# A change to a kernel

A Trainium2 kernel in raw Bass. Each change is traced through the code before it is run; then its result is given, and at the end why.

## The inputs

From the reference program:

~~~python
D_MODEL = 1024
BATCH = 1
SEQ = 512
DEPTH = 1
CHUNK = 64
D_MIX = D_MODEL
D_GMLP = D_MIX // 2
GMLP_GROUPS = 4
GMLP_GROUP_DIM = D_GMLP // GMLP_GROUPS
GMLP_BLOCK = 128
D_SB = D_MIX - D_GMLP
SB_HEADS = 8
SB_HEAD_DIM = D_SB // SB_HEADS
SB_QBLOCK = 128
N_EXPERTS = 64
TOP_K = 8
N_GROUPS = 8
TOPK_GROUPS = 4
D_EXPERT = D_MODEL // 4
D_SHARED = D_EXPERT
ROUTED_SCALE = 2.5
EPS = 1e-6
D_IN = 2 * D_GMLP + 3 * D_SB
kernel_name = 'hybrid_gmlp_stickbreak_moe_block'
_drawn_inputs = setup_inputs
def setup_inputs(seed: int = 0) -> dict:
    key = jax.random.key(seed)
    ks = jax.random.split(key, 24)
    n = lambda k, shape, s: jax.random.normal(k, shape, jnp.float32) * s
    L, D, E, F = DEPTH, D_MODEL, N_EXPERTS, D_EXPERT
    return {
        'x': n(ks[0], (BATCH, SEQ, D), 1.0),
        'c': n(ks[1], (BATCH, D), 1.0),
        'w_ada': n(ks[2], (L, D, 6 * D), 0.5 * D ** -0.5),
        'b_ada': n(ks[3], (L, 6 * D), 0.02),
        'g_pre_mix': 1.0 + n(ks[4], (L, D), 0.02),
        'w_in': n(ks[5], (L, D, D_IN), D ** -0.5),
        'ln_sgu_g': 1.0 + n(ks[6], (L, D_GMLP), 0.02),
        'ln_sgu_b': n(ks[7], (L, D_GMLP), 0.02),
        'w_spatial': n(ks[8], (L, GMLP_GROUPS, GMLP_BLOCK, GMLP_BLOCK), GMLP_BLOCK ** -0.5),
        'b_spatial': 1.0 + n(ks[9], (L, GMLP_GROUPS, GMLP_BLOCK), 0.1),
        'g_branch': 1.0 + n(ks[10], (L, D_MIX), 0.02),
        'w_out': n(ks[11], (L, D_MIX, D), D_MIX ** -0.5),
        'g_post_mix': 1.0 + n(ks[12], (L, D), 0.02),
        'g_pre_ffn': 1.0 + n(ks[13], (L, D), 0.02),
        'w_router': n(ks[14], (L, D, E), D ** -0.5),
        'router_bias': n(ks[15], (L, E), 0.01),
        'w_gate': n(ks[16], (L, E, D, F), D ** -0.5),
        'w_up': n(ks[17], (L, E, D, F), D ** -0.5),
        'w_down': n(ks[18], (L, E, F, D), F ** -0.5),
        'ws_gate': n(ks[19], (L, D, D_SHARED), D ** -0.5),
        'ws_up': n(ks[20], (L, D, D_SHARED), D ** -0.5),
        'ws_down': n(ks[21], (L, D_SHARED, D), D_SHARED ** -0.5),
        'g_post_ffn': 1.0 + n(ks[22], (L, D), 0.02),
    }
def setup_inputs(seed=0):
    import zlib
    import numpy as np
    out = dict(_drawn_inputs(seed))
    spreads = {}
    factors = {'g_pre_mix': 3.143,
     'ln_sgu_g': 6.824,
     'ln_sgu_b': 7.047,
     'g_branch': 4.027,
     'g_post_mix': 3.784,
     'g_post_ffn': 8.0}
    for name, (base, spread) in spreads.items():
        noise = np.random.default_rng([zlib.crc32(name.encode()), seed]).standard_normal(out[name].shape)
        drawn = base * np.exp(spread * noise) if base else spread * noise
        out[name] = __import__('jax').numpy.asarray(drawn.astype(out[name].dtype))
    for name, factor in factors.items():
        out[name] = (out[name] * factor).astype(out[name].dtype)
    return out
~~~

## The kernel

This version passes the check below. Parts that the changes do not touch are left out, as marked.

~~~python
from contextlib import ExitStack
import concourse.bass as bass
from concourse import mybir
F32 = mybir.dt.float32
F32R = mybir.dt.float32r
BF16 = mybir.dt.bfloat16
I32 = mybir.dt.int32
ALU = mybir.AluOpType
ACT = mybir.ActivationFunctionType
AX_X = mybir.AxisListType.X
P = 128
D = 1024
T = 512
TT = T // P
KD = D // P
KH = KD // 2
# ... lines 17 to 27 left out
F = 256
KF = F // P
# ... lines 30 to 32 left out
BANK = 512
OVER = TOPK * T // P
COLS = E + OVER + 6
# ... lines 36 to 43 stand in the diff
    with ExitStack() as ctx:
        def sem(name):
            return ctx.enter_context(nc.semaphore(name))
        base = 16512
        def at(name, shape, dt, off):
            return nc.alloc_sbuf_tensor_at(name, shape, dt, offset=base + off)
# ... lines 50 to 57 stand in the diff
        acc = at("acc", [P, 2, D], F32, 16 * KB)
        grow = at("grow", [P, D], F32, 24 * KB)
        lng = at("lng", [P, DG], F32, 28 * KB)
# ... lines 61 to 63 left out
        wraw = at("wraw", [P, 2, KH, 512], F32, 48 * KB)
        wphi = at("wphi", [P, 2, KH, 512], F32R, 64 * KB)
        wplo = at("wplo", [P, 2, KH, 512], F32R, 80 * KB)
# ... lines 67 to 82 left out
        wsgu = at("wsgu", [P, 2, KD, F], F32, 80 * KB)
        xs = at("xs", [P, TT, D], F32, 144 * KB)
        z1 = at("z1", [P, TT, KD, P], F32, 160 * KB)
        u_sb = at("u_sb", [P, TT, DG], F32, 128 * KB)
        v_sb = at("v_sb", [P, TT, DG], F32, 168 * KB)
# ... lines 88 to 95 stand in the diff
        junk = at("junk", [P, D], F32, 184 * KB)
        at_sb = at("at_sb", [P, 2, 1280], F32, 184 * KB)
        scores = at("scores", [P, TT, E], F32, 184 * KB)
# ... lines 99 to 117 left out
        vtab = small("vtab", [P, TT, COLS, VC], BF16)
# ... lines 119 to 130 left out
        sg = small("sg", [P, F], F32)
# ... lines 132 to 169 left out
        offs = small("offs", [P, OVER], F32)
# ... lines 171 to 177 left out
        def bank(b, n=1):
            return ps[:, b * BANK:(b + n) * BANK]
# ... lines 180 to 257 left out
        count_mm = sem("count_mm")
        ext_ok = sem("ext_ok")
        start_mm = sem("start_mm")
        selx_ok = sem("selx_ok")
        over_mm = sem("over_mm")
        over_ok = sem("over_ok")
        fill_ok = sem("fill_ok")
# ... lines 265 to 273 stand in the diff
        gather_go = sem("gather_go")
# ... lines 275 to 282 stand in the diff
        at_tr = sem("at_tr")
        actt_ok = sem("actt_ok")
        dn_mm = sem("dn_mm")
        y_ok = sem("y_ok")
        idxs_ok = sem("idxs_ok")
        scattered = [sem(f"scattered{s}") for s in range(SLOTS)]
# ... lines 289 to 313 left out
        GU_BANK = [6, 2]
# ... lines 315 to 320 left out
        def after(i, s, d):
            n = s + d
            return i + n // 2, n % 2
        def num(i, s):
            return i * 2 + s
        def pair_out(ac, A, ct):
# ... lines 327 to 329 left out
            A(sq[:, :], bank(6), ACT.Square)
            A(mixhi[1][:, ct, :], bank(6), ACT.Copy, scale=gb[:, 4 + ct:5 + ct]).then_inc(o_ev, 1)
        block = ctx.enter_context(nc.Block())
        @block.sync
        def _(sp):
            sp.dma_start(c_col[:, :], c.rearrange("(p k) -> p k", k=KD)).then_inc(c_in, 16)
            for n in range(4 * len(CHUNKS)):
                g, q = CHUNKS[n // 4], n % 4
                if n == 2:
                    for t in range(TT):
                        sp.dma_start(xs[:, t, :], x[t * P:(t + 1) * P, :]).then_inc(x_in[t], 16)
                slot, _, before = ada_slot(n)
                if before is not None:
                    sp.wait_ge(ada_used, before + 1)
                if n == 16:
                    sp.wait_ge(row_ok, 1)
                    sp.dma_start(grow[:, :], g_pre_ffn.partition_broadcast(P)).then_inc(grow_in, 16)
                if n == 21:
                    sp.wait_ge(row_ok, 2)
                    sp.dma_start(grow[:, :], g_post_ffn.partition_broadcast(P)).then_inc(grow_in, 16)
                sp.dma_start(ada[slot][:, :, :], ada_v[:, 2 * q:2 * q + 2, g * D:(g + 1) * D])\
                  .then_inc(ada_in[slot], 16)
            sp.wait_ge(proj_mm, 4 * PIECES)
            for n in range(2 * KD):
                if n >= WO_RING:
                    sp.wait_ge(wohi_ok, n - WO_RING + 1)
                    sp.wait_ge(wolo_ok, n - WO_RING + 1)
                sp.dma_start(woraw[:, n % WO_RING], wo_v[:, n // 2, (n % 2) * 512:(n % 2 + 1) * 512])\
                  .then_inc(wo_in[n % WO_RING], 16)
            def load_gate_up(e, s):
                sp.dma_start(raw[:, s, 0, :], wg_v[bass.ds(e, 1)].rearrange("e p f -> p (e f)")).then_inc(wg_in[s], 16)
                sp.dma_start(raw[:, s, 1, :], wu_v[bass.ds(e, 1)].rearrange("e p f -> p (e f)")).then_inc(wu_in[s], 16)
            def load_down(e, s):
                sp.dma_start(rawd[:, s].rearrange("p k n -> p (k n)"), wd_v[bass.ds(e, 1)].rearrange("e p f -> p (e f)"))\
                  .then_inc(wd_in[s], 16)
            for t in range(TT):
                if t == TT - 1:
                    sp.wait_ge(wo_mm, TT)
                    load_gate_up(0, 0)
                    load_gate_up(1, 1)
                sp.wait_ge(h2_ok, t + 1)
# ... lines 371 to 390 stand in the diff
            sp.wait_ge(over_ok, 1)
            m = sp.value_load(npair[0:1, 0:1], min_val=0, max_val=OVER // 2)
            with sp.If(m > 0):
                with sp.Fori(E // 2, m + E // 2) as i:
                    for s in range(SLOTS):
                        e = sp.value_load(eid[0:1, bass.ds(num(i, s), 1)], min_val=0, max_val=E - 1)
                        e_down = sp.value_load(eid[0:1, bass.ds(num(i - 1, s), 1)], min_val=0, max_val=E - 1)
                        refill(i, s, e, e_down)
            for s in range(SLOTS):
                e_down = sp.value_load(eid[0:1, bass.ds(m * 2 + (E - 2 + s), 1)], min_val=0, max_val=E - 1)
                sp.wait_ge(dn_mm, m * 2 + (E - 3 + s))
                load_down(e_down, s)
            for s in range(SLOTS):
                sp.wait_ge(scattered[s], m * 16 + 16 * (E // 2))
            for t in range(TT):
                for g in range(2):
                    sp.dma_start(yall[:, t, 4 * g:4 * g + 4], y_v[t][:, 4 * g:4 * g + 4]).then_inc(y_in[2 * t + g], 16)
            for t in range(TT):
                sp.wait_ge(out_ok, t + 1)
                sp.dma_start(out[t * P:(t + 1) * P, :], xs[:, t, :]).then_inc(out_done, 16)
            sp.wait_ge(out_done, 16 * TT)
        @block.gpsimd
        def _(gp):
# ... lines 414 to 436 left out
            gp.sem_inc(const_ok, 1)
            for i in range(PIECES + 1):
                if i < PIECES:
# ... lines 440 to 446 left out
                    gp.dma_start(wraw[:, i % 2], win_v[:, KH * h:KH * (h + 1), COLG[g]:COLG[g] + 512])\
                      .then_inc(win_in[i % 2], 16)
                if i >= 1:
                    j = i - 1
                    gp.wait_ge(wphi_ok, j + 1)
                    gp.tensor_tensor(wplo[:, j % 2, KH // 2:], wraw[:, j % 2, KH // 2:],
                                     wphi[:, j % 2, KH // 2:].bitcast(F32), ALU.subtract).then_inc(wplo_pool, 1)
# ... lines 454 to 459 left out
            for j in range(2 * KD):
                gp.wait_ge(wohi_ok, j + 1)
                cols = slice((j % 2) * 512, (j % 2 + 1) * 512)
                gp.tensor_tensor(wolo[:, j // 2, cols], woraw[:, j % WO_RING], wohi[:, j // 2, cols].bitcast(F32),
                                 ALU.subtract).then_inc(wolo_ok, 1)
# ... lines 465 to 472 left out
            then(gp.memset(vtab[:, :, :, :], 0.0))
            for t in range(TT):
                then(gp.iota(vtab[:, t, :, 0], [[0, COLS]], base=(TT - 1 - t) * P, channel_multiplier=0,
                             allow_small_or_imprecise_dtypes=True))
                then(gp.iota(vtab[:, t, :, 1], [[0, COLS]], base=P, channel_multiplier=-1,
                             allow_small_or_imprecise_dtypes=True))
            gp.sem_inc(const_ok, 1)
            def gather(i, s):
                gp.wait_ge(idx_ok, num(i, s) + 1)
                if not (isinstance(i, int) and i == 0):
                    gp.wait_ge(ht_tr, num(i, s) - 1)
                gp.sem_inc(gather_go, 1)
                gp.indirect_dma_start(out=hg[s][:, :, :].rearrange("p k q -> p (k q)"), out_offset=None,
                                      in_=h_rows, in_offset=bass.IndirectOffsetOnAxis(ap=idxg[s][:, 0:1], axis=0),
                                      bounds_check=last_row, oob_is_err=False).then_inc(gathered[s], 16)
            def scatter(i, s):
                gp.wait_ge(y_ok, num(i, s) + 1)
                gp.wait_ge(idxs_ok, num(i, s) + 1)
                gp.sem_inc(scatter_go, 1)
# ... lines 492 to 516 stand in the diff
            gather(0, 1)
            gather(1, 0)
            step_pool(0, 1, late=False)
            step_pool(1, 0, late=False)
            gp.wait_ge(over_ok, 1)
            n = gp.value_load(nover[0:1, 0:1], min_val=0, max_val=OVER)
            with gp.If(n > 0):
                with gp.Fori(0, n) as j:
                    e = gp.value_load(eid[0:1, bass.ds(j + E, 1)], min_val=0, max_val=E - 1)
                    gp.tensor_tensor(posb[:, :, bass.ds(j + E, 1)].rearrange("p t b -> p (t b)"),
                                     posb[:, :, bass.ds(e, 1)].rearrange("p t b -> p (t b)"),
                                     offs[:, bass.ds(j, 1)].to_broadcast([P, TT]), ALU.add)
                    gp.tensor_copy(vtab[:, :, bass.ds(j + E, 1), :].rearrange("p t b v -> p t (b v)"),
                                   vtab[:, :, bass.ds(e, 1), :].rearrange("p t b v -> p t (b v)"))
            gp.sem_inc(fill_ok, 1)
            step_pool(1, 1)
            m = gp.value_load(npair[0:1, 0:1], min_val=0, max_val=OVER // 2)
            with gp.Fori(2, E // 2) as i:
                for s in range(SLOTS):
                    step_pool(i, s)
            with gp.If(m > 0):
                with gp.Fori(E // 2, m + E // 2) as i:
                    for s in range(SLOTS):
# ... lines 540 to 543 left out
            for t in range(TT):
                gp.wait_ge(y_in[2 * t + 1], 16)
                then(gp.tensor_tensor(yall[:, t, 4], yall[:, t, 4], yall[:, t, 5], ALU.add))
                gp.tensor_tensor(yall[:, t, 4], yall[:, t, 4], yall[:, t, 6], ALU.add).then_inc(ypool_ok, 1)
        @block.scalar
        def _(ac):
            A = nc.scalar.activation
# ... lines 551 to 567 left out
            A(sc_col[:, :], c_col[:, :], ACT.Silu).then_inc(sc_ok, 1)
            roots = [0]
            def take_root(st, c0=0, c1=TT):
                roots[0] += 1
                ac.wait_ge(var_ok, roots[0])
                A(root[:, st, c0:c1], var[:, st, c0:c1], ACT.Sqrt).then_inc(root_ok, 1)
            for t in range(TT):
                ac.wait_ge(x_in[t], 16)
                ins = A(junk[:, :], xs[:, t, :], ACT.Square, accum_out=stat[:, ST_X, t:t + 1])
# ... lines 577 to 579 left out
            for t in range(TT):
                A(z1[:, t].rearrange("p k q -> p q k"), xs[:, t, :].rearrange("p (q k) -> p q k", k=KD),
                  ACT.Copy, scale=rs[:, ST_X, t:t + 1]).then_inc(z_ok, 1)
            def piece_high(i):
# ... lines 584 to 586 left out
                A(wphi[:, i % 2], wraw[:, i % 2], ACT.Copy).then_inc(wphi_ok, 1)
# ... lines 588 to 611 left out
            def gated_out(k):
                ac.wait_ge(og_tr, k + 1)
                A(mixhi[0][:, k, :], bank(4 + k % 2), ACT.Copy, scale=gb[:, k:k + 1]).then_inc(og_ev, 1)
# ... lines 615 to 645 left out
            for t in range(TT):
                ins = A(junk[:, 0:DG], u_sb[:, t, :], ACT.Square, accum_out=stat[:, ST_G, t:t + 1])
# ... lines 648 to 651 left out
            for h in range(HEADS + 1):
                if h < HEADS:
# ... lines 654 to 656 left out
                    A(beta[:, h % 2], ps[:, 0:1280], ACT.Sigmoid).then_inc(beta_ok, 1)
                    A(rest[:, h % 2], ps[:, 0:1280], ACT.Sigmoid, scale=-1.0).then_inc(beta_ok, 1)
                if h >= 1:
# ... lines 660 to 663 left out
                    A(at_sb[:, g % 2, :], ps[:, 3 * BANK:3 * BANK + 1280], ACT.Copy).then_inc(a_ok, 1)
                if h < HEADS:
                    for n in (2 * h, 2 * h + 1):
                        ac.wait_ge(wo_in[n % WO_RING], 16 * (n // WO_RING + 1))
                        A(wohi[:, n // 2, (n % 2) * 512:(n % 2 + 1) * 512], woraw[:, n % WO_RING], ACT.Copy)\
                            .then_inc(wohi_ok, 1)
                if h >= 3 and h % 2 == 1:
                    pair_out(ac, A, (h - 3) // 2)
            pair_out(ac, A, 3)
            take_root(ST_X)
            def shared_silu(t):
# ... lines 675 to 677 left out
                A(sg[:, :], bank(SH_BANK[t])[:, 0:F], ACT.Silu).then_inc(ssg_ok, 1)
            def shared_evac(t):
                ac.wait_ge(sat_tr, t + 1)
                if t >= 2:
                    ac.wait_ge(sdn_mm, t - 1)
                A(sht[:, t % 2], bank(6)[:, 0:F].rearrange("p (k q) -> p k q", k=KF), ACT.Copy)\
                    .then_inc(sat_ev, 1)
# ... lines 685 to 698 stand in the diff
                    ac.wait_ge(rs_g_ok, 1)
                    ac.wait_ge(rs_sb_ok, 1)
                if t >= 2:
                    ac.wait_ge(h2_ok, t - 1)
                b0 = (t % 2) * 4
                A(o_sb[:, t % 2, :], bank(b0, 2), ACT.Copy, scale=rs[:, ST_G, t:t + 1]).then_inc(wo_a, 1)
            def squares_s(t):
                ac.wait_ge(wo_o, t + 1)
                A(junk[:, :], o_sb[:, t % 2, :], ACT.Square, accum_out=stat[:, ST_S, t:t + 1]).then_inc(sumsq, 1)
            def squares_o(t):
                ac.wait_ge(wo_x, t + 1)
                A(junk[:, :], xs[:, t, :], ACT.Square, accum_out=stat[:, ST_O, t:t + 1]).then_inc(sumsq, 1)
            def rows_out(t):
                ac.wait_ge(h2_tr, t + 1)
                A(h2t[:, :, t * P:(t + 1) * P], bank(H2_BANK[t], 2).rearrange("p (k q) -> p k q", k=KD), ACT.Copy)\
                    .then_inc(h2_ev, 1)
# ... lines 715 to 723 stand in the diff
            def y_out(i, s):
                ac.wait_ge(dn_mm, num(i, s) + 1)
                if not (isinstance(i, int) and i == 0):
                    ac.wait_ge(scattered[s], i * 16)
                A(ysb[s][:, :], bank(4, 2), ACT.Copy).then_inc(y_ok, 1)
# ... lines 729 to 739 stand in the diff
                if t >= 2:
                    rows_out(t - 2)
                if t >= 1:
                    take_root(ST_O, t - 1, t)
                squares_s(t)
                take_root(ST_S, t, t + 1)
                if t == TT - 1:
                    rows_out(2)
# ... lines 748 to 761 stand in the diff
            shared_silu(2)
            shared_silu(3)
# ... lines 764 to 770 stand in the diff
            for b in range(3, 6):
                step_act(b // 2, b % 2, 3)
            with ac.Fori(3, E // 2) as i:
                for s in range(SLOTS):
# ... lines 775 to 777 left out
            with ac.If(m > 0):
                with ac.Fori(E // 2, m + E // 2) as i:
                    for s in range(SLOTS):
# ... lines 781 to 788 left out
            for t in range(TT):
                ac.wait_ge(ysum_ok, t + 1)
                A(junk[:, :], yall[:, t, 0, :], ACT.Square, accum_out=stat[:, ST_S, t:t + 1]).then_inc(sumsq, 1)
                take_root(ST_S, t, t + 1)
        @block.tensor
        def _(pe):
            mm = pe.matmul
# ... lines 796 to 799 left out
            def h1_transposes(k):
                for t in range(TT):
                    ins = transpose(bank(H1_BANK[k])[:, t * P:(t + 1) * P], z1[:, t, k, :])
# ... lines 803 to 805 left out
            for ch in range(2):
                pe.wait_ge(acc_ok, ch + 1)
                cols = acc[:, ch, :].rearrange("p (q k) -> p k q", k=KD)
                for k in range(KD):
                    ins = mm(ps[:, 7 * BANK + ch * KD + k:7 * BANK + ch * KD + k + 1], cols[:, k, :],
# ... lines 811 to 814 left out
            def modulation_row(ch):
# ... lines 816 to 818 left out
                for hf in range(2):
                    ins = mm(bank(6 + hf), ones[:, :], acc[:, ch % 2, hf * 512:(hf + 1) * 512],
                             start=True, stop=True)
                ins.then_inc(mod_mm, 1)
            def project(i):
# ... lines 824 to 826 left out
                if i < 2:
                    pe.wait_ge(h1_dve, KH * (i + 1))
# ... lines 829 to 962 left out
            def router(t):
                pe.wait_ge(h2_ev, t + 1)
                for k in range(KD):
                    ins = mm(ps[:, 2 * BANK + t * E:2 * BANK + (t + 1) * E], h2t[:, k, t * P:(t + 1) * P],
# ... lines 967 to 969 left out
            def shared_up(t):
                for k in range(KD):
                    ins = mm(bank(SH_BANK[t]), h2t[:, k, t * P:(t + 1) * P], wsgu[:, :, k, :],
                             start=(k == 0), stop=(k == KD - 1))
                ins.then_inc(sgu_mm, 1)
            def shared_tr(t):
# ... lines 976 to 980 left out
                for k in range(KF):
                    ins = transpose(bank(6)[:, k * P:(k + 1) * P], act_s[:, k, :])
                ins.then_inc(sat_tr, 1)
            def shared_down(t):
# ... lines 985 to 987 left out
                for hf in range(2):
                    for k in range(KF):
                        ins = mm(bank(4 + hf), sht[:, t % 2, k, :], wsd[:, k, hf * 512:(hf + 1) * 512],
                                 start=(k == 0), stop=(k == KF - 1))
                ins.then_inc(sdn_mm, 1)
            def positions():
                pe.wait_ge(sel_ok, 1)
                for t in range(TT):
                    for t2 in range(t + 1):
                        ins = mm(ps[:, 7 * BANK + t * E:7 * BANK + (t + 1) * E], (ustrb if t2 == t else onesb)[:, :],
                                 selb[:, t2, :], start=(t2 == 0), stop=(t2 == t))
                ins.then_inc(cnt_mm, 1)
            def tokens():
                for t in range(TT):
                    ins = mm(ps[0:E, OV:OV + 1], selb[:, t, :], onesb[:, 0:1], start=(t == 0), stop=(t == TT - 1))
                ins.then_inc(count_mm, 1)
            def indices(i, s):
                pe.wait_ge(onehot_ok, num(i, s) + 1)
                for t in range(TT):
                    ins = mm(ps[:, 7 * BANK:7 * BANK + VC], s_onehot[:, t, :], vcur[:, t, :],
                             start=(t == 0), stop=(t == TT - 1))
                ins.then_inc(idx_mm, 1)
# ... lines 1010 to 1031 stand in the diff
                pe.wait_ge(act_ok, num(i, s) + 1)
                for k in range(KF):
                    ins = transpose(ps[:, 3 * BANK + k * P:3 * BANK + (k + 1) * P], act_s[:, k, :])
                ins.then_inc(at_tr, 1)
            def down(i, s):
                pe.wait_ge(wd_in[s], i * 16 + 16)
                pe.wait_ge(actt_ok, num(i, s) + 1)
                if not (isinstance(i, int) and num(i, s) == 0):
                    pe.wait_ge(y_ok, num(i, s))
                for hf in range(2):
                    for k in range(KF):
                        ins = mm(bank(4 + hf), actt[:, k, :], rawd[:, s, k, hf * 512:(hf + 1) * 512],
                                 start=(k == 0), stop=(k == KF - 1))
                ins.then_inc(dn_mm, 1)
            def block_pe(i, s):
                rows_in(*after(i, s, 1))
                indices(*after(i, s, 3))
                gate_up(i, s, 0, 3)
                acts_tr(*after(i, s, -1))
                gate_up(i, s, 3, KD)
                down(*after(i, s, -1))
# ... lines 1053 to 1088 left out
            mm(ps[0:1, OV + 2:OV + 3], extb[:, :], onesb[0:E, 0:1], start=True, stop=True).then_inc(start_mm, 1)
# ... lines 1090 to 1092 left out
            mm(ps[:, OV + 128:OV + 128 + OVER], ones[0:E, :], jm[:, :], start=True, stop=True).then_inc(over_mm, 1)
# ... lines 1094 to 1108 left out
        def _(v):
# ... lines 1110 to 1117 left out
            def factor(st, width, c0=0, c1=TT, src=None, wait=True):
# ... lines 1119 to 1122 left out
                V.tensor_scalar(vv_, stat[:, st, c0:c1] if src is None else src, 1.0 / width, EPS,
                                ALU.mult, ALU.add).then_inc(var_ok, 1)
# ... lines 1125 to 1132 left out
            def weigh_piece(n):
# ... lines 1134 to 1151 left out
                if q == 3:
                    v.sem_inc(acc_ok, 1)
# ... lines 1154 to 1157 left out
            def gated_low(k):
                v.wait_ge(og_ev, k + 1)
                low_out(0, k, bank(4 + k % 2)).then_inc(og_lo, 1)
            for n in range(8):
                weigh_piece(n)
                if n == 2:
                    factor(ST_X, D)
                    v.sem_inc(rs_x_ok, 1)
# ... lines 1166 to 1171 left out
            V.tensor_tensor(b1c[:, :], m[:, KD:2 * KD], bsh[:, :], ALU.add).then_inc(ab_ok, 1)
            v.wait_ge(ab_ok, 1)
            def piece_low(i):
                v.wait_ge(wphi_ok, i + 1)
                V.tensor_tensor(wplo[:, i % 2, 0:KH // 2], wraw[:, i % 2, 0:KH // 2],
                                wphi[:, i % 2, 0:KH // 2].bitcast(F32), ALU.subtract).then_inc(wplo_dve, 1)
# ... lines 1178 to 1196 left out
            def gate(g):
                v.wait_ge(mixed_mm, g + 1)
                V.scalar_tensor_tensor(out=u_sb[:, :, g * P:(g + 1) * P],
                                       in0=bank(4 + g % 2).rearrange("p (t q) -> p t q", t=TT),
                                       scalar=bsp[:, g:g + 1], in1=u_sb[:, :, g * P:(g + 1) * P],
                                       op0=ALU.add, op1=ALU.mult).then_inc(og_ok, 1)
# ... lines 1203 to 1245 left out
            v.sem_inc(rs_g_ok, 1)
            mod_row(5, ga2, 3, False)
            def pair_low(ct):
                v.wait_ge(o_ev, ct + 1)
                low_out(1, ct, bank(6)).then_inc(o_lo, 1)
# ... lines 1251 to 1261 left out
            then(V.tensor_reduce(stat[:, ST_X, :],
                                 ps[:, 7 * BANK:7 * BANK + 16].rearrange("p (t c) -> p t c", t=TT), AX_X, ALU.add))
            factor(ST_X, DG, wait=False)
            v.sem_inc(rs_sb_ok, 1)
            def project_out(t):
                v.wait_ge(wo_a, t + 1)
                o = o_sb[:, t % 2, :]
                V.scalar_tensor_tensor(out=o, in0=bank((t % 2) * 4 + 2, 2), scalar=rs[:, ST_X, t:t + 1], in1=o,
                                       op0=ALU.mult, op1=ALU.add).then_inc(wo_o, 1)
            def residual(t):
# ... lines 1272 to 1275 left out
                V.tensor_tensor(xs[:, t, :], xs[:, t, :], o, ALU.add).then_inc(wo_x, 1)
            def second_norm(t):
# ... lines 1278 to 1284 left out
                V.tensor_tensor(h2p[:, t % 2].rearrange("p k q -> p q k"),
                                o.rearrange("p (q k) -> p q k", k=KD),
                                b2[:, :].rearrange("p (q k) -> p q k", k=KD), ALU.add).then_inc(h2_ok, 1)
# ... lines 1288 to 1293 left out
            def shared_act(t):
                v.wait_ge(ssg_ok, t + 1)
                if t >= 1:
                    v.wait_ge(sat_tr, t)
# ... lines 1298 to 1304 stand in the diff
                                 rb[:, :].unsqueeze(1).to_broadcast([P, TT, E]), ALU.add))
            for t in range(TT):
                for g in range(EG):
                    ins = V.max(top2[:, t, g, :], biased[:, t, g * EPG:(g + 1) * EPG])
            then(ins)
            then(V.tensor_tensor(gs[:, :, :], top2[:, :, :, 0], top2[:, :, :, 1], ALU.add))
            mine = gs[:, :, :].unsqueeze(3).to_broadcast([P, TT, EG, EG])
            other = gs[:, :, :].unsqueeze(2).to_broadcast([P, TT, EG, EG])
# ... lines 1313 to 1321 left out
            then(V.tensor_tensor(gcmp[:, :, :, :], gcmp[:, :, :, :], gcmp2[:, :, :, :], ALU.add))
            then(V.tensor_reduce(gm[:, :, :], gcmp[:, :, :, :], AX_X, ALU.add))
            then(V.tensor_scalar(gm[:, :, :], gm[:, :, :], float(TOPG), None, ALU.is_lt))
            shared_act(1)
            gmb = gm[:, :, :].unsqueeze(3).to_broadcast([P, TT, EG, EPG])
            then(V.tensor_tensor(masked[:, :, :].rearrange("p t (g e) -> p t g e", g=EG),
                                 biased[:, :, :].rearrange("p t (g e) -> p t g e", g=EG), gmb, ALU.mult))
            then(V.tensor_scalar(gm[:, :, :], gm[:, :, :], -NEG, NEG, ALU.mult, ALU.add))
            then(V.tensor_tensor(masked[:, :, :].rearrange("p t (g e) -> p t g e", g=EG),
                                 masked[:, :, :].rearrange("p t (g e) -> p t g e", g=EG), gmb, ALU.add))
# ... lines 1332 to 1340 left out
            then(V.tensor_reduce(wsum[:, :], gates[:, :, 0:E], AX_X, ALU.add))
# ... lines 1342 to 1346 left out
            for t in range(TT):
                ins = V.tensor_tensor_scan(rank[:, t, :], ones[:, 0:E], sel[:, t, :], 0.0, ALU.mult, ALU.add)
            then(ins)
            then(V.tensor_tensor(rank[:, :, :], rank[:, :, :], sel[:, :, :], ALU.subtract))
            then(V.tensor_scalar(rank[:, :, :], rank[:, :, :], -float(T), float((TOPK - 1) * T), ALU.mult, ALU.add))
            v.wait_ge(const_ok, 2)
            V.tensor_copy(vtab[:, :, 0:E, 2], rank[:, :, :])
            for part_ in range(3):
                then(V.tensor_copy(vtab[:, :, 0:E, 3 + part_], gates[:, :, :]))
# ... lines 1356 to 1361 left out
            then(V.tensor_scalar(posb[:, :, 0:E], posm[:, :, :], -1.0, None, ALU.add))
            def over_count():
# ... lines 1364 to 1366 left out
                for lim in (256.5, 384.5):
                    then(V.scalar_tensor_tensor(out=ext[:, 0:1], in0=cnt, scalar=lim, in1=ext[:, 0:1],
                                                op0=ALU.is_gt, op1=ALU.add))
                V.tensor_copy(extb[:, :], ext[:, 0:1]).then_inc(ext_ok, 1)
            def over_select():
# ... lines 1372 to 1374 left out
                then(V.tensor_scalar(npair[:, :], nover[:, :], 1.0, None, ALU.add))
                then(V.tensor_scalar(npair[:, :], npair[:, :], 1, None, ALU.logical_shift_right))
                then(V.tensor_scalar(tmp32[:, :], iot32[:, :], ext[:, 1:2], None, ALU.subtract))
# ... lines 1378 to 1380 left out
                then(V.scalar_tensor_tensor(out=jm[:, :], in0=tmp32[:, :], scalar=1.0, in1=selx[:, :],
                                            op0=ALU.add, op1=ALU.mult))
                V.tensor_scalar(jm[:, :], jm[:, :], -float(P), None, ALU.mult).then_inc(selx_ok, 1)
            def over_tables():
                v.wait_ge(over_mm, 1)
                V.tensor_copy(offs[:, :], ps[:, OV + 128:OV + 128 + OVER])
                V.tensor_copy(eid[:, E:E + OVER], ps[0:1, OV + 64:OV + 64 + OVER]).then_inc(over_ok, 1)
            def col(tile, b):
                if isinstance(b, int):
                    return tile[:, b:b + 1]
                return tile[:, bass.ds(b, 1)]
            def onehot(i, s):
                b = num(i, s)
                src = vtab[:, :, b, :] if isinstance(b, int) else \
                    vtab[:, :, bass.ds(b, 1), :].rearrange("p t b v -> p t (b v)")
                V.tensor_copy(vcur[:, :, :], src)
                for t in range(TT):
                    pcol = posb[:, t, b:b + 1] if isinstance(b, int) else posb[:, t, bass.ds(b, 1)]
                    ins = V.tensor_scalar(s_onehot[:, t, :], iotab[:, :], pcol, None, ALU.is_equal)
                ins.then_inc(onehot_ok, 1)
            def tables(i, s):
                b = num(i, s)
                v.wait_ge(idx_mm, b + 1)
                if not (isinstance(i, int) and i == 0):
                    v.wait_ge(gathered[s], i * 16)
                both = slotv[:, :, b] if isinstance(b, int) else slotv[:, :, bass.ds(b, 1)].rearrange("p a b -> p (a b)")
                V.tensor_reduce(both, ps[:, 7 * BANK:7 * BANK + VC].rearrange("p (a c) -> p a c", a=2),
                                AX_X, ALU.add).then_inc(slotv_ok, 1)
                v.wait_ge(slotv_ok, b + 1)
                V.tensor_scalar(col(destr, b), both[:, 0:1], -1.0, float(NO_ROW), ALU.mult, ALU.add)\
                 .then_inc(destr_ok, 1)
# ... lines 1412 to 1422 stand in the diff
                V.scalar_tensor_tensor(out=act_s[:, :, :].rearrange("p k q -> p q k"),
# ... lines 1424 to 1433 stand in the diff
                V.tensor_copy(idxs[s][:, :], col(destr, num(i, s))).then_inc(idxs_ok, 1)
# ... lines 1435 to 1445 stand in the diff
            tables(0, 0)
            onehot(0, 1)
            shared_act(3)
            tables(0, 1)
# ... lines 1450 to 1456 stand in the diff
            over_tables()
            step_dve(0, 1, late=False)
# ... lines 1459 to 1462 left out
            with v.Fori(3, E // 2) as i:
                for s in range(SLOTS):
                    step_dve(i, s)
            m = v.value_load(npair[0:1, 0:1], min_val=0, max_val=OVER // 2)
            with v.If(m > 0):
                with v.Fori(E // 2, m + E // 2) as i:
                    for s in range(SLOTS):
# ... lines 1470 to 1474 left out
            for t in range(TT):
                v.wait_ge(y_in[2 * t], 16)
                then(V.tensor_tensor(yall[:, t, 0, :], yall[:, t, 0, :], ysh[t][:, :], ALU.add))
                for r in (1, 2, 3, 7, 4):
# ... lines 1479 to 1482 left out
                    ins = V.tensor_tensor(yall[:, t, 0, :], yall[:, t, 0, :], yall[:, t, r, :], ALU.add)
# ... lines 1484 to 1487 left out
                V.tensor_tensor(xs[:, t, :], xs[:, t, :], yall[:, t, 0, :], ALU.add).then_inc(out_ok, 1)
# ... lines 1489 to 1508 left out
~~~

## The check

Each version is built for the chip and then run in the instruction-level simulator with its race detector on. The run must end, and the outputs must be finite and agree with the reference within bounds. A version can fail by a data race, a semaphore race, a deadlock, NaN or inf, wrong values, a read of memory that it has not written, or a refusal by the build. The simulator fills memory that was never written with NaN and refuses most reads of bytes that still belong to an earlier tile. The race detector takes semaphore waits and drains, with what follows from them, as order. Queue order serves between TensorE's matmuls and transposes, except in the row-tile case below; on another engine it does not order a compute instruction's write after an earlier compute instruction's read, whatever the distance. It also counts as data races, when nothing orders them, two engines on one PSUM bank and 32-partition quadrant, reads included; two matmuls from different row tiles of one tiling mode into one bank and quadrant; and two Pool instructions in which different Q7 cores both read or both write the same 16 partitions, the cores being counted from each operand's start partition. A wait on an engine's compute instruction covers its earlier compute instructions. Most reads of SBUF or PSUM bytes last written under another tensor's name are refused, padding included.

## Change 1, to the kernel above

~~~diff
--- before.py
+++ after.py
@@ -36,8 +36,6 @@
 VC = 6
 NO_ROW = TOPK * T
 SLOTS = 2
-HC = 1024
-DVE_C = 768
 def block_kernel(nc, x, c, w_ada, b_ada, g_pre_mix, w_in, ln_sgu_g, ln_sgu_b, w_spatial, b_spatial,
                  g_branch, w_out, g_post_mix, g_pre_ffn, w_router, router_bias, w_gate, w_up,
                  w_down, ws_gate, ws_up, ws_down, g_post_ffn, out):
@@ -50,8 +48,6 @@
         KB = 1024
         raw = at("raw", [P, SLOTS, 2, 2048], F32, 0)
         rawd = at("rawd", [P, SLOTS, KF, D], F32, 32 * KB)
-        whi = at("whi", [P, SLOTS, 2, 2048], F32R, 48 * KB)
-        wlo = [at("wlo0", [P, 2, 2048], F32R, 96 * KB), at("wlo1", [P, 2, 2048], F32R, 80 * KB)]
         yall = at("yall", [P, TT, TOPK, D], F32, 0)
         ada = [at("ada0", [P, 2, D], F32, 0), at("ada1", [P, 2, D], F32, 8 * KB),
                at("ada2", [P, 2, D], F32, 136 * KB)]
@@ -88,8 +84,7 @@
         o_sb = at("o_sb", [P, 2, D], F32, 32 * KB)
         h2p = at("h2p", [P, 2, KD, P], F32, 112 * KB)
         hg = [at("hg0", [P, KD, P], F32, 160 * KB), at("hg1", [P, KD, P], F32, 164 * KB)]
-        hthi = [at("hthi0", [P, KD, P], F32R, 168 * KB), at("hthi1", [P, KD, P], F32R, 120 * KB)]
-        htlo = [at("htlo0", [P, KD, P], F32R, 124 * KB), at("htlo1", [P, KD, P], F32R, 128 * KB)]
+        ht = [at("ht0", [P, KD, P], F32, 168 * KB), at("ht1", [P, KD, P], F32, 124 * KB)]
         ysb = [at("ysb0", [P, D], F32, 132 * KB), at("ysb1", [P, D], F32, 112 * KB)]
         b2 = at("b2", [P, D], F32, 176 * KB)
         ga2 = at("ga2", [P, D], F32, 180 * KB)
@@ -265,9 +260,6 @@
         wg_in = [sem(f"wg_in{s}") for s in range(SLOTS)]
         wu_in = [sem(f"wu_in{s}") for s in range(SLOTS)]
         wd_in = [sem(f"wd_in{s}") for s in range(SLOTS)]
-        hi_ok = sem("hi_ok")
-        lo_dve = sem("lo_dve")
-        lo_pool = sem("lo_pool")
         onehot_ok = sem("onehot_ok")
         idx_mm = sem("idx_mm")
         idx_ok = sem("idx_ok")
@@ -275,8 +267,8 @@
         scatter_go = sem("scatter_go")
         gathered = [sem(f"gathered{s}") for s in range(SLOTS)]
         ht_tr = sem("ht_tr")
-        hthi_ok = sem("hthi_ok")
-        htlo_ok = sem("htlo_ok")
+        ht_act = sem("ht_act")
+        ht_dve = sem("ht_dve")
         gu_mm = sem("gu_mm")
         silu_ok = sem("silu_ok")
         act_ok = sem("act_ok")
@@ -371,20 +363,17 @@
                 sp.dma_start(h_rows[t * P:(t + 1) * P, :], h2p[:, t % 2].rearrange("p k q -> p (k q)"))\
                   .then_inc(h2_out[t % 2], 16)
             load_down(0, 0)
-            def split_done(b):
-                sp.wait_ge(lo_dve, b * 2 + 2)
-                sp.wait_ge(lo_pool, b * 2 + 2)
-            split_done(0)
-            load_gate_up(2, 0)
             sp.wait_ge(sdn_mm, TT)
             load_down(1, 1)
-            split_done(1)
+            sp.wait_ge(gu_mm, 1)
+            load_gate_up(2, 0)
+            sp.wait_ge(gu_mm, 2)
             load_gate_up(3, 1)
             def refill(i, s, e, e_down):
-                split_done(num(*after(i, s, -2)))
-                load_gate_up(e, s)
                 sp.wait_ge(dn_mm, num(*after(i, s, -3)))
                 load_down(e_down, s)
+                sp.wait_ge(gu_mm, num(*after(i, s, -1)))
+                load_gate_up(e, s)
             with sp.Fori(2, E // 2) as i:
                 for s in range(SLOTS):
                     refill(i, s, num(i, s), num(i - 1, s))
@@ -492,25 +481,13 @@
                 gp.indirect_dma_start(out=y_rows, out_offset=bass.IndirectOffsetOnAxis(ap=idxs[s][:, 0:1], axis=0),
                                       in_=ysb[s][:, :], in_offset=None,
                                       bounds_check=last_routed, oob_is_err=False).then_inc(scattered[s], 16)
-            def low_rest(i, s, half):
-                gp.wait_ge(hi_ok, num(i, s) * 2 + (half + 1))
-                c0, c1 = half * HC + DVE_C, (half + 1) * HC
-                gp.tensor_tensor(wlo[s][:, :, c0:c1], raw[:, s, :, c0:c1], whi[:, s, :, c0:c1].bitcast(F32),
-                                 ALU.subtract).then_inc(lo_pool, 1)
             def step_pool(i, s, late=True):
                 if late:
                     scatter(*after(i, s, -3))
                 gather(*after(i, s, 2))
-                low_rest(i, s, 0)
-                low_rest(i, s, 1)
             gp.wait_ge(wo_mm, TT)
             gp.memset(hg[0][:, :, :], 0.0)
             then(gp.memset(hg[1][:, :, :], 0.0))
-            for half in range(2):
-                gp.wait_ge(hi_ok, half + 1)
-                cols = slice(half * HC, (half + 1) * HC)
-                gp.tensor_tensor(wlo[0][:, :, cols], raw[:, 0, :, cols], whi[:, 0, :, cols].bitcast(F32),
-                                 ALU.subtract).then_inc(lo_pool, 1)
             gp.wait_ge(h2_out[0], 16 * TT // 2)
             gp.wait_ge(h2_out[1], 16 * TT // 2)
             gather(0, 0)
@@ -685,14 +662,6 @@
             def shared_rows(t):
                 ac.wait_ge(sdn_mm, t + 1)
                 A(ysh[t][:, :], bank(4, 2), ACT.Copy).then_inc(sdn_ev, 1)
-            def high(i, s, half):
-                if half == 0:
-                    ac.wait_ge(wg_in[s], i * 16 + 16)
-                    ac.wait_ge(wu_in[s], i * 16 + 16)
-                    if not (isinstance(i, int) and i == 0):
-                        ac.wait_ge(gu_mm, num(i, s) - 1)
-                cols = slice(half * HC, (half + 1) * HC)
-                A(whi[:, s, :, cols], raw[:, s, :, cols], ACT.Copy).then_inc(hi_ok, 1)
             def branch_g(t):
                 ac.wait_ge(wo_mm, t + 1)
                 if t == 0:
@@ -715,9 +684,9 @@
             def silu(i, s):
                 ac.wait_ge(gu_mm, num(i, s) + 1)
                 A(sg[:, :], bank(GU_BANK[s])[:, 0:F], ACT.Silu).then_inc(silu_ok, 1)
-            def ht_high(i, s):
+            def ht_first(i, s):
                 ac.wait_ge(ht_tr, num(i, s) + 1)
-                A(hthi[s][:, :, :], bank(0, 2).rearrange("p (k q) -> p k q", k=KD), ACT.Copy).then_inc(hthi_ok, 1)
+                A(ht[s][:, 0:KH, :], bank(0).rearrange("p (k q) -> p k q", k=KH), ACT.Copy).then_inc(ht_act, 1)
             def act_rows(i, s):
                 ac.wait_ge(at_tr, num(i, s) + 1)
                 A(actt[:, :, :], bank(3)[:, 0:F].rearrange("p (k q) -> p k q", k=KF), ACT.Copy).then_inc(actt_ok, 1)
@@ -729,11 +698,9 @@
             def step_act(i, s, late):
                 if late >= 3:
                     y_out(*after(i, s, -3))
-                ht_high(i, s)
-                high(i, s, 0)
+                ht_first(i, s)
                 if late >= 2:
                     act_rows(*after(i, s, -2))
-                high(i, s, 1)
                 silu(*after(i, s, -1))
             for t in range(TT):
                 branch_g(t)
@@ -748,14 +715,12 @@
                 squares_o(t)
             take_root(ST_O, TT - 1, TT)
             shared_silu(0)
-            high(0, 0, 0)
             rows_out(TT - 1)
             ac.wait_ge(lg_mm, 1)
             A(scores[:, :, :], ps[:, 2 * BANK:2 * BANK + TT * E].rearrange("p (t e) -> p t e", t=TT),
               ACT.Sigmoid).then_inc(sig_ok, 1)
             shared_evac(0)
             shared_silu(1)
-            high(0, 0, 1)
             shared_rows(0)
             shared_evac(1)
             shared_rows(1)
@@ -764,7 +729,7 @@
             shared_evac(2)
             shared_rows(2)
             shared_evac(3)
-            ht_high(0, 0)
+            ht_first(0, 0)
             shared_rows(3)
             step_act(0, 1, 1)
             step_act(1, 0, 2)
@@ -1010,22 +975,20 @@
             def rows_in(i, s):
                 pe.wait_ge(gathered[s], i * 16 + 16)
                 if not (isinstance(i, int) and num(i, s) == 0):
-                    pe.wait_ge(htlo_ok, num(i, s))
+                    pe.wait_ge(ht_act, num(i, s))
+                    pe.wait_ge(ht_dve, num(i, s))
                 for k in range(KD):
                     ins = transpose(ps[:, k * P:(k + 1) * P], hg[s][:, k, :])
                 ins.then_inc(ht_tr, 1)
             def gate_up(i, s, k0, k1):
                 if k0 == 0:
-                    pe.wait_ge(htlo_ok, num(i, s) + 1)
+                    pe.wait_ge(wg_in[s], i * 16 + 16)
+                    pe.wait_ge(wu_in[s], i * 16 + 16)
+                    pe.wait_ge(ht_act, num(i, s) + 1)
+                    pe.wait_ge(ht_dve, num(i, s) + 1)
                 for k in range(k0, k1):
-                    if k == 0 or k == KH:
-                        pe.wait_ge(lo_dve, num(i, s) * 2 + (1 + k // KH))
-                        pe.wait_ge(lo_pool, num(i, s) * 2 + (1 + k // KH))
-                    hi, lo = whi[:, s, :, k * F:(k + 1) * F], wlo[s][:, :, k * F:(k + 1) * F]
-                    out_ = bank(GU_BANK[s])
-                    mm(out_, hthi[s][:, k, :], hi, start=(k == 0), stop=False)
-                    mm(out_, hthi[s][:, k, :], lo, start=False, stop=False)
-                    ins = mm(out_, htlo[s][:, k, :], hi, start=False, stop=(k == KD - 1))
+                    ins = mm(bank(GU_BANK[s]), ht[s][:, k, :], raw[:, s, :, k * F:(k + 1) * F],
+                             start=(k == 0), stop=(k == KD - 1))
                 if k1 == KD:
                     ins.then_inc(gu_mm, 1)
             def acts_tr(i, s):
@@ -1298,7 +1261,6 @@
                 V.tensor_tensor(act_s[:, :, :].rearrange("p k q -> p q k"),
                                 bank(SH_BANK[t])[:, F:2 * F].rearrange("p (q k) -> p q k", k=KF),
                                 sg[:, :].rearrange("p (q k) -> p q k", k=KF), ALU.mult).then_inc(sact_ok, 1)
-            v.sem_inc(lo_dve, 2)
             shared_act(0)
             v.wait_ge(sig_ok, 1)
             then(V.tensor_tensor(biased[:, :, :], scores[:, :, :],
@@ -1412,11 +1374,6 @@
                 v.wait_ge(destr_ok, b + 1)
                 V.tensor_scalar(idxg[s][:, :], col(destr, b), NO_ROW | (T - 1), None, ALU.bitwise_and)\
                  .then_inc(idx_ok, 1)
-            def low(i, s, half):
-                v.wait_ge(hi_ok, num(i, s) * 2 + (half + 1))
-                c0, c1 = half * HC, half * HC + DVE_C
-                V.tensor_tensor(wlo[s][:, :, c0:c1], raw[:, s, :, c0:c1], whi[:, s, :, c0:c1].bitcast(F32),
-                                ALU.subtract).then_inc(lo_dve, 1)
             def times_up(i, s):
                 v.wait_ge(silu_ok, num(i, s) + 1)
                 gate_ = slotv[:, 1, num(i, s):num(i, s) + 1] if isinstance(i, int) else slotv[:, 1, bass.ds(num(i, s), 1)]
@@ -1424,10 +1381,9 @@
                                        in0=sg[:, :].rearrange("p (q k) -> p q k", k=KF), scalar=gate_,
                                        in1=bank(GU_BANK[s])[:, F:2 * F].rearrange("p (q k) -> p q k", k=KF),
                                        op0=ALU.mult, op1=ALU.mult).then_inc(act_ok, 1)
-            def ht_low(i, s):
-                v.wait_ge(hthi_ok, num(i, s) + 1)
-                V.tensor_tensor(htlo[s][:, :, :], bank(0, 2).rearrange("p (k q) -> p k q", k=KD),
-                                hthi[s][:, :, :].bitcast(F32), ALU.subtract).then_inc(htlo_ok, 1)
+            def ht_second(i, s):
+                v.wait_ge(ht_tr, num(i, s) + 1)
+                V.tensor_copy(ht[s][:, KH:KD, :], bank(1).rearrange("p (k q) -> p k q", k=KH)).then_inc(ht_dve, 1)
             def rows_of(i, s):
                 if not (isinstance(i, int) and i == 0):
                     v.wait_ge(scattered[s], i * 16)
@@ -1435,11 +1391,9 @@
             def step_dve(i, s, late=True):
                 if late:
                     rows_of(*after(i, s, -3))
-                ht_low(i, s)
+                ht_second(i, s)
                 tables(*after(i, s, 2))
                 onehot(*after(i, s, 3))
-                low(i, s, 0)
-                low(i, s, 1)
                 times_up(*after(i, s, -1))
             onehot(0, 0)
             shared_act(2)
@@ -1450,7 +1404,7 @@
             onehot(1, 0)
             over_count()
             v.wait_ge(sat_tr, TT)
-            ht_low(0, 0)
+            ht_second(0, 0)
             over_select()
             tables(1, 0)
             onehot(1, 1)
~~~

### Trace

1. The diff, in order.
 - Constants `HC` and `DVE_C` go, as do `whi` and `wlo`.
 - `hthi`/`htlo` become `ht`, F32: ht0 at 168..172 KB, ht1 at 124..128 KB.
 - Semaphores `hi_ok`, `lo_dve`, `lo_pool`, `hthi_ok` and `htlo_ok` go; `ht_act` and `ht_dve` come.
 - SP: the `split_done` waits become `gu_mm` waits, and loads are reordered.
 - Pool: `low_rest` and the first wlo work go.
 - ACT: `high` goes; `ht_first` copies bank 0 into k 0..3.
 - PE: `rows_in` and `gate_up` take new waits, with one F32 matmul per k.
 - DVE: `low` and `sem_inc(lo_dve, 2)` go; `ht_second` copies bank 1 into k 4..7.

2. Operand legality. `ht[s][:, k, :]` is F32 [128,128]; `raw[:, s, :, k*F:(k+1)*F]` is F32 [128,2,256], 512 columns, one bank. `shared_up` has the same F32 pairing and 512 columns. Both copies write 4x128 F32 into SBUF from one PSUM bank, by ACT and DVE, which the Trainium skill's PSUM page allows. Full F32 operands replace the three-term split product, so the value computed is the same product.

3. Are all `ht` bytes written, under that name, before the read? ACT fills 0:KH and DVE fills KH:KD. `gate_up` waits `ht_act` and `ht_dve` >= num+1, so for b=0 both are at 1 and all eight k are present. Raw bytes: PE now waits `wg_in[s]` and `wu_in[s]` >= i*16+16. For b=4 (i=2, slot 0) that is 48, reached after loads of experts 0, 2 and 4. These waits sit under `k0 == 0`; the k0=3 half follows on the same queue.

4. Does `ht[s]` get overwritten while an older `gate_up` reads it? `ht_first(b)` waits `ht_tr` >= b+1. In `block_pe(b-1)`, `rows_in(b)` is issued after the whole of `gate_up(b-2)`. The TensorE page states that matmuls complete in program order, so b+1 covers that reader. `ht_second` has the same wait.

5. Banks 0 and 1. ACT reads bank 0 while DVE reads bank 1: different banks, no collision. `rows_in(b)` waits `ht_act` and `ht_dve` >= b, so both reads of b-1 are complete before the transposes overwrite. For b=0 the earlier users lie partly in unprinted lines, and the transposes' gate `gathered` is unaltered.

6. The gate/up banks `[6, 2]`. Can `gate_up(b)` start while silu or times_up of b-2 still reads? `silu(b-2)` ends `step_act(b-1)`, before `ht_first(b)`; `times_up(b-2)` ends `step_dve(b-1)`, before `ht_second(b)`. The two waits cover both. At b=0 bank 6 was read by `shared_evac(3)`, which precedes `ht_first(0, 0)`.

7. SP refills. Expert 2 goes to slot 0 after `gu_mm` 1 and expert 3 to slot 1 after 2. `refill(2,0)`: after -3 gives (0,1), `dn_mm` >= 1, so down 0 is finished with rawd slot 0; after -1 gives (1,1), `gu_mm` >= 3, so expert 2 is finished with raw slot 0. `refill(2,1)`: `dn_mm` >= 2 and `gu_mm` >= 4. At b=63: `dn_mm` >= 60 frees the slot of down 59 for expert 61, and `gu_mm` >= 62 frees expert 61's raw slot. The count is exact each time. Each gate/up reload follows a `gu_mm`, and each down reload a `dn_mm`, whose matmuls had waited the previous load, so no two loads share a slot semaphore in flight.

8. Could the new SP order deadlock? `down(2)` in block 3 needs the load in `refill(2,0)`, issued after only `dn_mm` 1, from block 1. `gate_up(4)` in block 4 needs `gu_mm` 3, from block 2. `down(3)` in block 4 needs `refill(2,1)`, gated by `refill(2,0)`'s `gu_mm` 3 and `dn_mm` 2, from block 2. All gates lie in earlier blocks. On PE, `down(n-1)` in block n needs `act_rows(n-1)` in `step_act(n+1)`; its `ht_first(n+1)` needs `rows_in(n+1)`, the first item of block n, and its `y_out(n-2)` needs block n-1. No cycle appears.

9. Orders lost with the removed waits. ACT lost `gu_mm` >= num-1 and the load waits; Pool and DVE lost `hi_ok`.
 - sg: `silu(n)` follows `act_rows(n-1)`, whose `at_tr` >= n comes after `act_ok` >= n, so `times_up(n-1)` has read it.
 - act_s: `times_up(n)` waits `silu_ok`, behind that same `at_tr`.
 - actt: from b=3 on, `y_out(n-1)` waits `dn_mm` n before `act_rows(n)`.
 - bank 3: `acts_tr(n)` waits `act_ok` n+1, behind `silu(n)`, which follows `act_rows(n-1)`.
 - s_onehot and vcur: `tables(n+2)` waits `idx_mm` n+3 before `onehot(n+3)`.
 - hg: `gather(b)` waits `ht_tr` >= b-1, the last reader of its slot.
 None rested on the removed semaphores.

10. Old tenants of the new addresses. ht1's first half is now written by ACT, where DVE wrote htlo0 earlier. ht0's second half moves from ACT to DVE; its known tenants are z1 and v_sb. `ht_tr` covers PE, and `sat_tr` with the router chain follows `h2_ev` from `rows_out(3)`. Other tenants are unprinted.

11. The end: `yall` occupies 0..128 KB and includes ht1. SP waits both `scattered[s]`; scatter waits `y_ok`, which follows `dn_mm` of the last pair, which follows its `gate_up` and both ht copies. The raw and rawd loads were waited by those matmuls. The tail lines are unprinted and unaltered.

12. Weighing. No fault follows from the printed lines. The riskiest new access is the DMA refill of `raw` while PE may read it directly; `sp.wait_ge(gu_mm, num(*after(i, s, -1)))` closes it with an exact count. The remaining risk is old tenants around 124 and 170 KB in left-out lines. The forecast is a pass.

Verdict before the run: it passes the check (chance of passing: 90 in 100).

### Result

The version failed with a data race.

~~~text
RaceCondition: Single-core race (core 0)
READ(vtab_108) without proper synchronization with prior op WRITE(vtab_108) which is Pool instruction #83, but this READ is only synchronized with Pool instructions through #76.
Prior Instruction I-746 :  PL TensorCopy out=[dt.bfloat16@vtab_108_set:R[Pool_tmp_757][[2448, 128], [612, 4], [1, 6]]] in=[dt.bfloat16@vtab_108_set:R[Pool_tmp_751][[2448, 128], [612, 4], [1, 6]]] 
Current Instruction I-3946 : DVE TensorCopy out=[dt.bfloat16@vcur_168_set:[[24, 128], [1, 24]]] in=[dt.bfloat16@vtab_108_set:R[DVE_tmp_3955][[2448, 128], [612, 4], [1, 6]]] 
~~~

## Trying a fix

The message pairs Pool's write of `vtab` (#83, a TensorCopy) with DVE's copy into `vcur`; DVE is ordered only through Pool #76. The write is `gp.tensor_copy(vtab[:, :, bass.ds(j + E, 1), :]...`, which carries no increment. The `gp.sem_inc(fill_ok, 1)` after the loop runs on the sequencer and does not await the copy. In the kernel above, `low_rest(1, 1)` followed the loop, and its `lo_pool` increment reached DVE through `gate_up`. Step 9 missed this: deleting `low_rest` removed Pool's last completion increment on compute before `onehot` reads column `E`. The `posb` add just before has the same gap. One repair is to make `fill_ok` follow completion. Counting and awaiting each loop copy does so and covers the add. DVE's wait on `fill_ok` is likely in a left-out line.

~~~diff
--- before.py
+++ after.py
@@ -258,4 +258,5 @@
         over_ok = sem("over_ok")
         fill_ok = sem("fill_ok")
+        fill_cp = sem("fill_cp")
         wg_in = [sem(f"wg_in{s}") for s in range(SLOTS)]
         wu_in = [sem(f"wu_in{s}") for s in range(SLOTS)]
@@ -505,5 +506,6 @@
                                      offs[:, bass.ds(j, 1)].to_broadcast([P, TT]), ALU.add)
                     gp.tensor_copy(vtab[:, :, bass.ds(j + E, 1), :].rearrange("p t b v -> p t (b v)"),
-                                   vtab[:, :, bass.ds(e, 1), :].rearrange("p t b v -> p t (b v)"))
+                                   vtab[:, :, bass.ds(e, 1), :].rearrange("p t b v -> p t (b v)")).then_inc(fill_cp, 1)
+                    gp.wait_ge(fill_cp, j + 1)
             gp.sem_inc(fill_ok, 1)
             step_pool(1, 1)
~~~

Iteration `j` brings `fill_cp` to exactly `j + 1` and waits for it, so every `posb` and `vtab` write has ended before `fill_ok` rises. With `n` at zero nothing is written. The change removed five semaphores and added two, so one more fits. The wait depends only on Pool's own copy and adds no cycle. What remains is the unprinted `fill_ok` wait on DVE, and a second order that the deleted split work may have carried. Chance of passing: 85 in 100.

The patched version passed the check.

The run confirms that awaiting each fill copy before `fill_ok` orders `vtab` for DVE; the patched version was not run on a chip. This cures the fault. `posb` had no run of its own. The wait inside the loop orders each fill iteration after the one before; one wait after the loop for all copies would be enough. That DVE's `fill_ok` wait stands in a left-out line was a guess, consistent with the pass but not shown by it. The repair need not rest on that wait: Pool issues its later gathers after the `fill_cp` waits, and `tables` waits for them at `gathered[s]` before `onehot` reads the overflow columns.

## Why change 1 failed

The rule: an increment on a sequencer instruction with no covering wait or drain before it is no completion signal for the engine's earlier compute; the Trainium skill's PSUM page says it of a trailing nop. Before the change, each `step_pool` from `step_pool(1, 1)` on ended in `low_rest` after the fill, and from `gate_up` the order reached DVE by `gu_mm`, `silu_ok` and `times_up`.

On a chip the read comes dozens of steps later; whether stale bytes would ever be read is not run.

The trace in hindsight. Step 9's list, "ACT lost `gu_mm` >= num-1 and the load waits; Pool and DVE lost `hi_ok`", leaves out PE's removed `pe.wait_ge(lo_pool, ...)`. Its "None rested on the removed semaphores" was checked only for sg, act_s, actt, bank 3, s_onehot, vcur and hg. For `vcur` it tested the destination's reuse, never the source `vtab`. No step visited the fill loop.

Asking which Pool completion still reaches DVE after the fill would have found none among the compute instructions before the overflow columns are read; the next such completion in the printed lines comes in the tail, where `ypool_ok` rises.

Steps 7 and 8 recount correctly, and the trace named no second fault. Step 12's "No fault follows from the printed lines" is false; it ranked old tenants as the remaining risk and missed this one.

To carry over. When a change deletes an engine's incrementing instructions, list that engine's earlier writes that have no increment of their own and find which later completion still carries them to each reader. A bare `sem_inc` after such writes does not count as their completion.
